# Transformer layer with two gated FFNs and sliding-window plus sparse attention

A Trainium2 kernel in Tile, and a series of changes to it. Each change is traced through the code, then its result is given.

The fp32 operands of the weight products are each split into a high and a low fp16 part, and `mm3` accumulates three products per block in PSUM. Each `ffn` handles its first pair of hidden blocks on its own path and the later ones with a seven-product fast scheme: `joint` issues the products of one job, while `todo` holds the steps that prepare the next weights and the down inputs. While `nc.on` is set, `Plan` records instructions, `Plan.run` orders them by their dependencies and by a model of the tile slots, and then emits them; otherwise each call is emitted at once. Within `manual_schedule` the PE, DVE, ACT and Pool engines keep the emitted order, and the framework adds the semaphores. Tiles share slots by tag, so when all slots of its tag are held, a tile's first write waits until an earlier tile of that tag has had its last access.

## The inputs

The reference program's inputs, by name, type and shape:

~~~text
x: float32 [1, 1024, 1024]
meta_tokens: float32 [16, 1024]
norm_ffn1: float32 [1, 1024]
w_ffn1_gate: float32 [1, 1024, 2816]
w_ffn1_up: float32 [1, 1024, 2816]
w_ffn1_down: float32 [1, 2816, 1024]
norm_mix: float32 [1, 1024]
w_in: float32 [1, 1024, 3780]
sinks: float32 [1, 8]
w_branch_sparse: float32 [1, 512, 1024]
w_branch_swa: float32 [1, 512, 1024]
w_out: float32 [1, 1024, 1024]
norm_ffn2: float32 [1, 1024]
w_ffn2_gate: float32 [1, 1024, 2816]
w_ffn2_up: float32 [1, 1024, 2816]
w_ffn2_down: float32 [1, 2816, 1024]
norm_final: float32 [1024]
~~~

## The kernel

This version passes the check below. Parts that the changes do not touch are left out, as marked.

~~~python
import heapq
import re
from contextlib import ExitStack
import numpy as np
import concourse.bass as bass
import concourse.tile as tile
from concourse import mybir
from concourse._compat import with_exitstack
F16 = mybir.dt.float16
F32 = mybir.dt.float32
I32 = mybir.dt.int32
U16 = mybir.dt.uint16
AF = mybir.ActivationFunctionType
ALU = mybir.AluOpType
P = 128
D = 1024
KD = D // P
SEQ = 1024
META = 16
T = META + SEQ
DFF = 2816
NF = DFF // P
NB = SEQ // P
HD = 64
TOPK = 256
ORDERED = {mybir.EngineType.PE, mybir.EngineType.DVE, mybir.EngineType.Activation, mybir.EngineType.Pool}
NEG = -1e30
MARK = -3e38
EPS = 1e-6
BYTES = {F16: 2, F32: 4, I32: 4, U16: 2}
WS = 256.0
HS = 0.25
HW = (528, 512)
HS0 = (0, 528, 1040)
SUB_ALL = (((0, 272), (272, 528)), ((0, 512),))
SUB_TOK = (((0, 512),), ((0, 512),))
F_GROUPS = ((0, 6), (6, 12), (12, 18), (18, 22))
class View:
    def __init__(self, base, ops, shape, dt):
        self.base, self.ops, self.shape, self.dt = base, ops, tuple(shape), dt
    def _with(self, op, shape, dt=None):
        return View(self.base, self.ops + (op,), shape, dt or self.dt)
    def __getitem__(self, idx):
        ops = self.ops or (("box", idx),)
        shape = np.broadcast_to(np.int8(0), self.shape)[idx].shape
        return View(self.base, ops + (lambda x: x[idx],), shape, self.dt)
    def rearrange(self, pattern, **sizes):
        def groups(text):
            return [(a or b).split() for a, b in re.findall(r"\(([^)]*)\)|(\S+)", text)]
# ... lines 50 to 58 left out
    def bitcast(self, dt):
        n = self.shape[-1] * BYTES[self.dt] // BYTES[dt]
        return self._with(lambda x: x.bitcast(dt), self.shape[:-1] + (n,), dt)
    def to_broadcast(self, shape):
        return self._with(lambda x: x.to_broadcast(shape), shape)
    def box(self):
# ... lines 65 to 69 left out
        for i, n in zip(idx, self.base.shape):
            if isinstance(i, int):
                res.append((i % n, i % n + 1))
            elif isinstance(i, slice) and (i.step in (None, 1)):
                a, b, _ = i.indices(n)
                res.append((a, b))
# ... lines 76 to 78 left out
    def get(self):
        x = self.base.real()
        for op in self.ops:
            if not isinstance(op, tuple):
                x = op(x)
        return x
class Lazy(View):
    def __init__(self, shape, dt, make, key, bufs, whole):
        View.__init__(self, self, (), shape, dt)
        self.make, self.key, self.bufs, self.whole = make, key, bufs, whole
        self.made = None
        self.live = False
        self.seen = []
        self.first = None
        self.uses, self.till = [], 0.0
    def real(self):
        if self.made is None:
            self.made = self.make()
        return self.made
TABLES = {AF.Sqrt: 0, AF.Silu: 1, AF.Exp: 2, AF.Tanh: 2, AF.Sign: 2}
def overlap(a, b):
    return a is None or b is None or all(x0 < y1 and y0 < x1 for (x0, x1), (y0, y1) in zip(a, b))
class Engine:
    def __init__(self, plan, name, real):
        self.__dict__.update(plan=plan, name=name, real=real)
    def __getattr__(self, op):
        return lambda *a, **k: self.plan.add(self, op, a, k)
class Plan:
    def __init__(self, nc, tc):
        self.nc, self.tc, self.on = nc, tc, False
        for name, real in (("tensor", "PE"), ("vector", "DVE"), ("scalar", "ACT"), ("gpsimd", "POOL"), ("sync", "SP")):
            setattr(self, name, Engine(self, real, getattr(nc, name)))
        self.items, self.old = [], []
        self.shift = 0
    def tile(self, pool, shape, dt, tag, name, bufs, psum=False):
        t = Lazy(shape, dt, lambda: pool.tile(shape, dt, tag=tag, name=name, bufs=bufs), (id(pool), tag), bufs, psum)
        if not self.on:
            t.real()
        return t
# ... lines 118 to 148 left out
    def add(self, engine, op, args, kw):
        if not self.on:
            give = lambda x: x.get() if isinstance(x, View) else x
            return getattr(engine.real, op)(*[give(a) for a in args], **{k: give(v) for k, v in kw.items()})
        outs = [a for a in args[:1]] + [kw[k] for k in ("out", "accum_out") if k in kw]
        ins = list(args[1:]) + [v for k, v in kw.items() if k not in ("out", "accum_out")]
        outs = [o for o in outs if isinstance(o, View)]
        ins = [o for o in ins if isinstance(o, View)]
        i = len(self.items)
        busy, done = self.cost(engine.name, op, outs, ins)
        if engine.name == "ACT" and "accum_out" in kw:
            busy, done = busy + 0.1, done + 0.19
        deps, new = set(), []
        for views, write in ((ins, False), (outs, True)):
            for v in views:
                b, box = v.base, v.box()
                for j, other, wrote in b.seen:
                    if (write or wrote) and j != i and (overlap(box, other) or b.whole and not (
                            engine.name == "PE" == self.items[j][0].name)):
                        deps.add(j)
                if write and (box is None or b.whole and engine.name != "PE"):
                    b.seen = []
                b.seen.append((i, box, write))
                if b.first is None:
                    b.first = i
                    if b.made is None:
                        new.append(b)
                    else:
                        self.old.append(b)
                elif b.made is None and b.first != i:
                    deps.add(b.first)
                if b.uses[-1:] != [i]:
                    b.uses.append(i)
        shared = sum(v.shape[1:] != (1,) for v in ins) > 1 and not any(v.base.whole for v in ins)
        self.items.append((engine, op, args, kw, busy, done, deps, new, i + self.shift, shared))
    def start(self):
        self.on = True
    def run(self, keep=(), margin=0.25, early=0.0):
        items, names = self.items, ("PE", "DVE", "ACT", "POOL", "SP")
        count = len(items)
        kept = {id(t.base) for t in keep}
        waits = [0] * count
        users = [[] for _ in range(count)]
        ready = [0.0] * count
        dies = [[] for _ in range(count)]
        queues, free = {}, {}
        tiles = {}
        for i, it in enumerate(items):
            for j in it[6]:
                users[j].append(i)
            waits[i] = len(it[6]) + len(it[7])
            for b in it[7]:
                queues.setdefault(b.key, []).append((i, b))
                free.setdefault(b.key, [-early] * b.bufs)
                tiles[id(b)] = b
        for b in {id(b): b for b in self.old + [t.base for t in keep if t.base.made is not None]}.values():
            if b.key in free and free[b.key]:
                free[b.key].pop()
            tiles[id(b)] = b
        for b in tiles.values():
            if id(b) not in kept:
                b.left = len(b.uses)
                for i in b.uses:
                    dies[i].append(b)
        for q in queues.values():
            q.reverse()
        future = {e: [] for e in names}
        now = {e: [] for e in names}
        clock = dict.fromkeys(names, 0.0)
        clock["SP"] = -early
        wire = [-early]
        pool_till, table = 0.0, None
        order, when = [], [0.0] * count
        def settle(i):
            e = items[i][0].name
            heapq.heappush(future[e], (ready[i], items[i][8], i))
        def grant(key):
            q, f = queues.get(key, ()), free[key]
            while q and f:
                i, b = q.pop()
                t = min(f)
                f.remove(t)
                ready[i] = max(ready[i], t)
                waits[i] -= 1
                if not waits[i]:
                    settle(i)
        for i in range(count):
            if not waits[i]:
                settle(i)
        for key in list(queues):
            grant(key)
        while len(order) < count:
# ... lines 241 to 258 left out
            elif e == "ACT" and len(args) > 2 and args[2] in TABLES:
                if TABLES[args[2]] != table:
                    table = TABLES[args[2]]
                    busy, done = busy + 1.3, done + 1.3
            clock[e] = t + busy
            end = t + done
            if e == "POOL" and op != "tensor_copy":
                pool_till = end
            if e == "SP":
                size = done - 2.2
                wire[0] = max(wire[0], t + 1.5) + size
                end = wire[0] + 1.2
            when[i] = t
            order.append(i)
            for j in users[i]:
                f = items[j][0].name
                lag = 0.04 if f == e else 0.07 + (margin if f == "PE" else 0.0)
                at = t if f == e == "PE" else end + lag
                ready[j] = max(ready[j], at)
                waits[j] -= 1
                if not waits[j]:
                    settle(j)
            for b in dies[i]:
                b.left, b.till = b.left - 1, max(b.till, end + 0.1)
                if b.key in free and not b.left:
                    free[b.key].append(b.till)
                    grant(b.key)
        self.on = False
        self.log = [(when[i], items[i]) for i in order]
        give = lambda x: x.get() if isinstance(x, View) else x
        with self.tc.manual_schedule(engines=ORDERED):
            for i in order:
                engine, op, args, kw = items[i][:4]
                getattr(engine.real, op)(*[give(a) for a in args], **{k: give(v) for k, v in kw.items()})
        for b in tiles.values():
            b.seen, b.first, b.uses, b.till = [], None, [], 0.0
        self.items, self.old = [], []
        return max(clock.values())
def blocks_of(subs):
    out = []
    for c0, c1 in subs:
        if (c1 - c0) % P:
            out.append((c0, c0 + META))
            c0 += META
        while c0 < c1:
            out.append((c0, c0 + P))
            c0 += P
    return out
@with_exitstack
def layer_kernel(ctx: ExitStack, tc: tile.TileContext, xT, gains, wgu1, wd1, win, wvi, wbs, wbw, wout,
                 wgu2, wd2, sinks, rope, m_swa0, m_swa, m_sp0, eye, out):
    nc = Plan(tc.nc, tc)
    cst = ctx.enter_context(tc.tile_pool(name="cst", bufs=1))
    big = ctx.enter_context(tc.tile_pool(name="big", bufs=1))
    dram = ctx.enter_context(tc.tile_pool(name="dram", bufs=1, space=bass.MemoryType.DRAM))
    ph = {}
    def new(pool, shape, dt, tag=None, name=None, bufs=1):
        return nc.tile(pool, shape, dt, tag or name, name, bufs, pool is ph.get("ps"))
    def open_phase(name):
        ph["stack"] = ExitStack()
        ph["sb"] = ph["stack"].enter_context(tc.tile_pool(name="sb" + name, bufs=1))
        ph["ps"] = ph["stack"].enter_context(
            tc.tile_pool(name="ps" + name, bufs=1, space=bass.MemoryType.PSUM))
        ph["mix"] = name == "mix"
    def close_phase():
        ph["stack"].close()
    def hp(shape, dt, name):
        return new(big, shape, dt, tag="hp", name=name, bufs=36)
    def ntmp(name):
        return new(big, [P, 528], F32, tag="nt", name=name, bufs=2)
    def tmp(shape, dt, name):
        return new(big, shape, dt, tag="late", name=name, bufs=8)
    atmp = tmp
    def mcst(shape, dt, name, bufs=1):
        return new(ph["sb"], shape, dt, tag=name, name=name, bufs=bufs)
    def mmps(name):
        return new(ph["ps"], [P, 512], F32, tag="mm", name=name, bufs=3)
    def qkps(name):
        return new(ph["ps"], [P, 512], F32, tag="qk", name=name, bufs=2)
    def trps(name):
        if not ph["mix"]:
            return new(ph["ps"], [P, ph["S"], 512], F32, tag="w", name=name, bufs=8 // ph["S"])[:, 0, :]
        return new(ph["ps"], [P, 512], F32, tag="tr", name=name, bufs=2)
    def small(w, name):
        pool = cst if name.startswith("n_") else ph["sb"]
        return new(pool, [P, w], F32, tag=name, name=name, bufs=2)
    def ptile(name):
        return new(ph["sb"], [P, T], F32, tag="P", name=name, bufs=3)
    open_phase("ffn1")
    ph["S"] = 2
    nc.start()
    h = [[hp([P, HW[x]], F32, "h") for _ in range(KD)] for x in range(2)]
    CUT = 272
    for k in range(KD):
        nc.sync.dma_start(h[0][k][:, :CUT], xT[k][:, :CUT])
    g_all = new(cst, [P, 4, KD], F32, name="g_all")
    nc.sync.dma_start(g_all, gains)
    ident = new(cst, [P, P], F32, name="ident")
    nc.sync.dma_start(ident, eye)
    ones = new(cst, [P, 1], F32, name="ones")
    nc.vector.memset(ones, 1.0)
    def load_raw(src, n):
        st = new(big, [P, 1024], F32, tag="wst", name="wst", bufs=2)
        nc.sync.dma_start(st[:, :n], src)
        return st
    def split_w(sp, st, n):
        nc.scalar.activation(sp[:, 0, :n], st[:, :n], AF.Copy, scale=WS)
        nc.vector.scalar_tensor_tensor(sp[:, 1, :n], st[:, :n], WS, sp[:, 0, :n],
                                       op0=ALU.mult, op1=ALU.subtract)
    def wsp_tile():
        return new(big, [P, 2, 1024], F16, tag="wsp", name="wsp", bufs=4)
    def load_w(src, n, st=None):
        if st is None:
            st = load_raw(src, n)
        sp = wsp_tile()
        nc.shift = -300
        split_w(sp, st, n)
        nc.shift = 0
        return sp
    def mm3(ps, w, wcols, xt, xcols, start, stop):
        nc.tensor.matmul(ps, w[:, 0, wcols], xt[:, 0, xcols], start=start, stop=False)
        nc.tensor.matmul(ps, w[:, 0, wcols], xt[:, 1, xcols], start=False, stop=False)
        nc.tensor.matmul(ps, w[:, 1, wcols], xt[:, 0, xcols], start=False, stop=stop)
    def proj(ps, w, u, c0, c1):
        nk = len(u)
        for k in range(nk):
            mm3(ps, w, slice(k * P, (k + 1) * P), u[k], slice(c0, c1), k == 0, k == nk - 1)
# ... lines 386 to 393 left out
    def new_acc():
        return new(big, [P, 528], F32, tag="acc", name="acc", bufs=2)
# ... lines 396 to 409 left out
    def newton(r, e, a):
        nc.vector.scalar_tensor_tensor(e, r, -0.5, r, op0=ALU.mult, op1=ALU.mult)
        nc.vector.tensor_mul(e, e, a)
        nc.vector.scalar_tensor_tensor(r, e, 1.5, r, op0=ALU.add, op1=ALU.mult)
# ... lines 414 to 424 left out
    def fpage(shape, dt, name):
        return new(ph["sb"], shape, dt, tag="fp", name=name, bufs=19)
    def ftmp(name):
        return new(ph["sb"], [P, 528], F32, tag="ft", name=name, bufs=6)
    def fbtmp(name):
        return new(ph["sb"], [P, 528], F32, tag="fb", name=name, bufs=5)
    def wide(name):
        return new(ph["ps"], [P, ph["S"], 512], F32, tag="w", name=name, bufs=8 // ph["S"])
    def norm_u(r, hs, gi, subs, keep=False, saved=None):
        width = hs[0].shape[1]
        u = [hp([P, 2, width], F16, "u") for _ in range(KD)]
# ... lines 436 to 450 left out
    def ffn(u, rb, hs, gi, wgu, wd, other_half, passes, saved, before_passes):
        S = ph["S"]
# ... lines 453 to 455 left out
        vb = lambda t: t[:, :512].rearrange("p (s w) -> p s w", s=S)
        def split_x(dst, src):
            nc.scalar.activation(dst[:, 0, :], src, AF.Copy)
            nc.vector.tensor_sub(dst[:, 1, :], src, dst[:, 0, :])
# ... lines 460 to 470 left out
        def halves_of(x):
            if x == 0:
                return [(s, s * wa, (s + 1) * wa) for s in range(S)]
            return [(0, 0, 512)]
        def plain(ps, w, tiles, x):
            for s, c0, c1 in halves_of(x):
                proj(ps[:, s, :c1 - c0], w, tiles, c0, c1)
        def pview(ps, x):
            return ps[:, :, :wa] if x == 0 else ps[:, 0:1, :512]
        def tview(t, x):
            return va(t) if x == 0 else t[:, None, :512]
        t_blocks = []
        def plain_pair(f):
            ws = [pre.pop(0) if pre else load_w(wgu[2 * f + i], 1024) for i in range(4)]
            vals = [None] * 4
            for x in range(2):
                if x == 1:
                    weights[0] = wide_weights(*jobs[0][1:3])
                    fetch(1)
                    t_blocks.extend(make_t())
                for i in range(2):
                    pg = wide("pg")
                    plain(pg, ws[2 * i], u[x], x)
                    s = fbtmp("silu")
                    nc.scalar.activation(tview(s, x), pview(pg, x), AF.Silu, scale=1.0 / WS)
                    if (x, i) == (0, 1):
                        other_half()
                    pu = wide("pu")
                    plain(pu, ws[2 * i + 1], u[x], x)
                    nc.vector.scalar_tensor_tensor(tview(s, x), pview(pu, x), HS / WS, tview(s, x),
                                                   op0=ALU.mult, op1=ALU.mult)
                    vals[2 * i + x] = s
            return vals
        def combine(a1, b1, a2, b2, t1):
            nc.gpsimd.tensor_sub(vb(t1), vb(b1), va(a1)[:, :, :wb])
            nc.gpsimd.tensor_sub(vb(b1), vb(b2), vb(b1))
            nc.gpsimd.tensor_sub(va(a1)[:, :, :wb], vb(b2), vb(t1))
            nc.gpsimd.tensor_sub(va(a2), va(a2), va(a1))
            return t1, a1, b1, a2
        WT = (512, S * wa, 512, S * wa)
        def make_t():
            res = [[], [], [], []]
            def gained(t, x, k):
                n = hs[x][k].shape[1]
                nc.vector.scalar_tensor_tensor(t[:, :n], hs[x][k], g_all[:, gi, k:k + 1], rb[x],
                                               op0=ALU.mult, op1=ALU.mult)
                return t
# ... lines 518 to 540 left out
        def sums(s1, s2, s3, s4, a11, a12, a21, a22):
            nc.vector.tensor_add(s1, a21, a22)
            nc.vector.tensor_sub(s2, s1, a11)
            nc.vector.tensor_sub(s3, a11, a21)
            nc.vector.tensor_sub(s4, a12, s2)
        def parts_of(x1, x2, x3, x4, n):
            return (x1, 0), (x1, n), (x2, 0), (x2, n), (x3, 0), (x3, n), (x4, 0)
        def high(sp, st, n):
            nc.scalar.activation(sp[:, 0, :n], st[:, :n], AF.Copy, scale=WS)
        def low(sp, st, n):
            nc.vector.scalar_tensor_tensor(sp[:, 1, :n], st[:, :n], WS, sp[:, 0, :n],
                                           op0=ALU.mult, op1=ALU.subtract)
        def sum_tiles():
            return [new(ph["sb"], [P, 1024], F32, tag="wS", name=n_, bufs=2) for n_ in ("sa", "sb")]
        def late_tiles():
            return (new(ph["sb"], [P, 2, 1024], F16, tag="ws", name="x3", bufs=2),
                    new(ph["sb"], [P, 2, 512], F16, tag="w4", name="x4", bufs=2))
        def wide_weights(src1, src2):
            r1 = load_raw(src1, 1024)
            r2 = load_raw(src2, 1024)
            x1 = wsp_tile()
            split_w(x1, r1, 1024)
            sa, sb = sum_tiles()
            lo, hi = slice(0, 512), slice(512, 1024)
            sums(sb[:, lo], sa[:, lo], sa[:, hi], sb[:, hi], r1[:, lo], r1[:, hi], r2[:, lo], r2[:, hi])
            x2 = wsp_tile()
            split_w(x2, sa, 1024)
            x3, x4 = late_tiles()
            split_w(x3, sb, 1024)
            split_w(x4, r2[:, hi], 512)
            return parts_of(x1, x2, x3, x4, 512)
        weights, fetched = {}, {}
        def fetch(i):
            if i < len(jobs):
                n = 2 * jobs[i][3]
                fetched[i] = [load_raw(src, n) for src in jobs[i][1:3]]
        def prepare(i):
            if i >= len(jobs):
                return []
            n = jobs[i][3]
            lo, hi, both = slice(0, n), slice(n, 2 * n), 2 * n
            r1, r2 = fetched.pop(i)
            x1, x2 = wsp_tile(), wsp_tile()
            sa, sb = sum_tiles()
            x3, x4 = late_tiles()
            weights[i] = parts_of(x1, x2, x3, x4, n)
            one, two = n / 750, n / 420
            v = nc.vector
            return [
                (0, lambda: high(x1, r1, both)),
                (one, lambda: v.tensor_add(sb[:, lo], r2[:, lo], r2[:, hi])),
                (0, lambda: high(x4, r2[:, hi], n)),
                (one, lambda: v.tensor_sub(sa[:, lo], sb[:, lo], r1[:, lo])),
                (one, lambda: v.tensor_sub(sa[:, hi], r1[:, lo], r2[:, lo])),
                (0, lambda: high(x2, sa, both)),
                (one, lambda: v.tensor_sub(sb[:, hi], r1[:, hi], sa[:, lo])),
                (two, lambda: low(x1, r1, both)),
                (one, lambda: low(x4, r2[:, hi], n)),
                (0, lambda: fetch(i + 1)),
                (0, lambda: high(x3, sb, both)),
                (two, lambda: low(x2, sa, both)),
                (two, lambda: low(x3, sb, both)),
            ]
        todo, tail = [], []
        def pump(t):
            while todo and t > 0:
                cost, step = todo.pop(0)
                step()
                t -= cost
        def drain():
            pump(1e9)
        def fast(weights, blocks, order):
            a11, a12, s2, s3, s1, s4, a22 = weights
            b11, b21, b22, t1, t2, t3, t4 = blocks
            what = {"p1": ("pa", a11, b11, wa, wa, True), "p6": ("pb", s2, t2, wa, wa, True),
                    "p7": ("pc", s3, t3, wb, wb, True), "p5": ("pd", s1, t1, wb, wb, True),
                    "c11": ("pa", a12, b21, wa, wa, False), "p74": ("pc", a22, t4, wa, wa, False),
                    "p53": ("pd", s4, b22, wb, wb, False), "p3": ("pb", s4, b22, wb, wb, True)}
            banks = {}
            share = sum(c for c, _ in todo) / len(order)
            for name in order:
                bank, w, tiles, stride, n, start = what[name]
                if bank not in banks:
                    banks[bank] = wide(bank)
                ps = banks[bank]
                product(ps, *w, tiles, stride, n, start, True)
                pump(share)
                yield name, ps[:, :, :n]
            drain()
        UP = ("p1", "p6", "p7", "p5", "c11", "p74", "p53")
        DOWN = ("p1", "p7", "p5", "p6", "c11", "p74", "p53")
        turn = [0]
        def joint(blocks, order):
            i = turn[0]
            turn[0] += 1
            own = prepare(i + 1)
            todo.extend(own[:7] + tail[:4] + own[7:10] + tail[4:] + own[10:])
            tail.clear()
            return fast(weights.pop(i), blocks, order)
        def half_products(m, blocks, first, done):
            make = fbtmp if m else ftmp
            for what, ps in joint(blocks, UP):
                if what == "p1":
                    base = fbtmp("base")
                    nc.scalar.activation(va(base), ps, AF.Copy)
                elif what == "p6":
                    nc.vector.tensor_add(va(base), ps, va(base))
                elif what == "c11":
                    first(ps)
                elif what == "p7":
                    c22 = make("c22")
                    nc.vector.tensor_add(vb(c22), ps, va(base)[:, :, :wb])
                elif what == "p5":
                    nc.vector.tensor_add(vb(c22), ps, vb(c22))
                    done(3, c22, vb(c22))
                elif what == "p74":
                    c21 = make("c21")
                    nc.vector.tensor_add(va(c21), ps, va(base))
                    done(2, c21, va(c21))
                else:
                    c12 = va(base)[:, :, :wb]
                    nc.vector.tensor_add(c12, ps, c12)
                    done(1, base, c12)
        def urgent(steps):
            for step in steps:
                nc.shift = -200
                yield step
                nc.shift = 0
        def first_products(m, blocks, first, done):
            for what, ps in urgent(joint(blocks, FIRST)):
                if what == "p1":
                    base = fbtmp("base")
                    nc.scalar.activation(va(base), ps, AF.Copy)
                elif what == "p3":
                    c12 = ftmp("c12")
                    nc.scalar.activation(vb(c12), ps, AF.Copy)
                elif what == "c11":
                    first(ps)
                elif what == "p7":
                    c22 = ftmp("c22")
                    nc.vector.tensor_add(vb(c22), ps, va(base)[:, :, :wb])
                elif what == "p5":
                    nc.vector.tensor_add(vb(c22), ps, vb(c22))
                    nc.vector.tensor_add(vb(c12), ps, vb(c12))
                elif what == "p6":
                    nc.vector.tensor_add(vb(c22), ps[:, :, :wb], vb(c22))
                    done(3, c22, vb(c22))
                    nc.vector.tensor_add(va(base), ps, va(base))
                    nc.vector.tensor_add(vb(c12), va(base)[:, :, :wb], vb(c12))
                    done(1, c12, vb(c12))
                else:
                    c21 = ftmp("c21")
                    nc.vector.tensor_add(va(c21), ps, va(base))
                    done(2, c21, va(c21))
        def gate_part(blocks):
            gates = [None] * 4
            def first(ps):
                t = ftmp("g11")
                nc.scalar.activation(va(t), ps, AF.Silu, scale=1.0 / WS)
                gates[0] = (t, va(t))
            def done(i, t, v):
                if i == 1:
                    c = ftmp("g12")
                    nc.scalar.activation(vb(c), v, AF.Silu, scale=1.0 / WS)
                    gates[1] = (c, vb(c))
                else:
                    nc.scalar.activation(v, v, AF.Silu, scale=1.0 / WS)
                    gates[i] = (t, v)
            half_products(0, blocks, first, done)
            return gates
        def up_part(blocks, gates):
            def done(i, v):
                g = gates[i][1]
                nc.vector.scalar_tensor_tensor(g, v, HS / WS, g, op0=ALU.mult, op1=ALU.mult)
            half_products(1, blocks, lambda ps: done(0, ps), lambda i, t, v: done(i, v))
            return [g[0] for g in gates]
        def add_down(d, x, ps, w, src=None):
            hv = va(hs[0][d])[:, :, :w] if x == 0 else vb(hs[1][d])
            nc.vector.scalar_tensor_tensor(hv, ps, DS, hv, op0=ALU.mult, op1=ALU.add)
        DS = 0.5 / (HS * WS)
        def fast_down(d, blocks):
            for what, ps in joint(blocks, DOWN):
                if what == "p1":
# ... lines 724 to 755 left out
        def first_pair():
# ... lines 757 to 771 left out
            def nblocks(s):
                x, c0, c1 = sl[s]
                return blocks_of(((c0, c1),))
# ... lines 775 to 799 left out
            def weight(i):
                split_w(sp[i], raws[i], 1024)
# ... lines 802 to 836 left out
            matmuls(2, order)
            r1, r2 = load_raw(jobs[0][1], 1024), load_raw(jobs[0][2], 1024)
            x1a, x1b = (fpage([P, 2, 512], F16, "x1") for _ in range(2))
            x2 = wsp_tile()
            sa, sb = sum_tiles()
            x3, x4 = late_tiles()
            lo, hi = slice(0, 512), slice(512, 1024)
            weights[0] = ((x1a, 0), (x1b, 0)) + parts_of(x2, x2, x3, x4, 512)[2:]
            for x1, half in ((x1a, lo), (x1b, hi)):
                high(x1, r1[:, half], 512), low(x1, r1[:, half], 512)
            sums(sb[:, lo], sa[:, lo], sa[:, hi], sb[:, hi], r1[:, lo], r1[:, hi], r2[:, lo], r2[:, hi])
            for dst, t, n in ((x3, sb, 1024), (x2, sa, 1024), (x4, r2[:, hi], 512)):
                high(dst, t, n), low(dst, t, n)
            tb = [[None] * 4 for _ in range(4)]
            for i in range(4):
                t1 = ftmp("t1")
                a1, b1, a2, b2 = un[0][i], un[1][i], un[0][i + 4], un[1][i + 4]
                nc.vector.tensor_sub(vb(t1), vb(b1), va(a1)[:, :, :wb])
                nc.vector.tensor_sub(vb(b1), vb(b2), vb(b1))
                nc.vector.tensor_sub(va(a1)[:, :, :wb], vb(b2), vb(t1))
                nc.vector.tensor_sub(va(a2), va(a2), va(a1))
                for j, t in enumerate((t1, a1, b1, a2)):
                    tb[j][i] = fpage([P, 2, WT[j]], F16, "tb")
                for j, t in ((0, t1), (2, b1), (1, a1), (3, a2)):
                    split_x(tb[j][i], t[:, :WT[j]])
            fetch(1)
            return vals, u, tb
        def first_gate(blocks):
            gates = [None] * 4
            def first(ps):
                t = ftmp("g11")
                nc.scalar.activation(va(t), ps, AF.Silu, scale=1.0 / WS)
                gates[0] = (t, va(t))
            def done(i, t, v):
                nc.scalar.activation(v, v, AF.Silu, scale=1.0 / WS)
                gates[i] = (t, v)
            first_products(0, blocks, first, done)
            return gates
        FIRST = ("p1", "p3", "c11", "p7", "p5", "p6", "p74")
        parts = [gate_part]
        if u is None:
            vals, u, t_blocks = first_pair()
            parts = [first_gate]
        else:
            vals = plain_pair(0)
            parts = [first_gate]
        blocks = (u[0][:4], u[0][4:], u[1][4:]) + tuple(t_blocks)
        with tc.manual_schedule(engines=ORDERED):
            for f0, f1 in F_GROUPS:
                last = f1 == NF
                made[0] = 0
                hid = []
                down = [[] for _ in range(7)]
                for f in range(f0, f1, 2):
                    if f:
                        vals = up_part(blocks, gates)
                    for i, c in enumerate((vals[0], vals[2], vals[3])):
                        split_later(down[i], c, i // 2)
                    if last:
                        extra = []
                        split_later(extra, vals[1], 1)
                        hid += [[down[0][-1], extra[0]], [down[1][-1], down[2][-1]]]
                        if f == NF - 2:
                            drain()
                    else:
                        spare = (ftmp if f == 0 else fbtmp)("t1")
                        quads = vals
                        todo.append((0, lambda: combine(*quads, spare)))
                        for i, t in ((0, spare), (2, vals[1]), (1, vals[0]), (3, vals[2])):
                            split_later(down[3 + i], t, i % 2 ^ 1, tail)
                    if f < NF - 2:
                        gates = (parts.pop() if parts else gate_part)(blocks)
                        if nc.on:
                            nc.run(keep=hs[0] + hs[1] + u[0] + u[1][4:] + sum(t_blocks, []) + [ident, ones, g_all]
                                   + [t for t, _ in gates] + [t for t, _ in weights[1]] + fetched[2]
                                   + sum(down, []))
                if not last:
                    for d in range(0, KD, 2):
                        fast_down(d, down)
        before_passes()
        ready = None
        for x, subs, done in passes:
            c0, c1 = subs[0][0], subs[-1][1]
            full = c1 - c0 == hs[x][0].shape[1]
            acc = new_acc()
            for d in range(KD):
                nd = (f1 - f0) * P
                w = load_w(wd[d // 2][:, 2 * f0 * P + d % 2 * nd:2 * f0 * P + (d % 2 + 1) * nd], nd)
                if ph["mix"]:
                    for a, b in subs:
                        ps = mmps("pdn")[:, :b - a]
                        proj(ps, w, [t[x] for t in hid], a, b)
                        hv = hs[x][d][:, a:b]
                        nc.vector.scalar_tensor_tensor(hv, ps, DS, hv, op0=ALU.mult, op1=ALU.add)
                    square_into(d, hs[x][d], acc)
                    if d == 0:
                        warm = small(1, "n_warm")
                        nc.scalar.activation(warm, acc[:, :1], AF.Sqrt)
                    if ready and d == 0:
                        r = norm_stats(*ready[:2])
                    if ready and d == 1:
                        ready[2](r)
                    continue
                ps = wide("pdn")
# ... lines 941 to 968 left out
    def mix_norm(x, r):
        u2.append(norm_u(r, h[x], 1, SUB_ALL[x]))
        for k in range(KD):
            nc.sync.dma_start(hsp[k][:, HS0[x]:HS0[x + 1]], h[x][k])
    def to_mix():
        close_phase()
        open_phase("mix")
        nc.start()
# ... lines 977 to 993 left out
    nc.vector.tensor_scalar(snk8, snk, 8.0, None, op0=ALU.mult)
    def rope_split(w1, w2, x, subs):
        ys = [tmp([P, 2, 528], F16, "ry") for _ in range(2)]
        o = subs[0][0]
        for c0, c1 in subs:
            w = c1 - c0
            p1 = mmps("rp1")
            proj(p1[:, :w], w1, u2[x], c0, c1)
            p2 = mmps("rp2")
            proj(p2[:, :w], w2, u2[x], c0, c1)
            for y, a, b, op in ((ys[0], p1, p2, ALU.subtract), (ys[1], p2, p1, ALU.add)):
                t1 = tmp([P, 528], F32, "rt1")
                t2 = tmp([P, 528], F32, "rt2")
                nc.vector.tensor_mul(t1[:, :w], a[:, :w], cos[x][:, c0:c1])
                nc.vector.tensor_mul(t2[:, :w], b[:, :w], sin[x][:, c0:c1])
                nc.gpsimd.tensor_tensor(out=t1[:, :w], in0=t1[:, :w], in1=t2[:, :w], op=op)
                nc.scalar.activation(y[:, 0, c0 - o:c1 - o], t1[:, :w], AF.Copy)
                nc.gpsimd.tensor_sub(y[:, 1, c0 - o:c1 - o], t1[:, :w], y[:, 0, c0 - o:c1 - o])
        return ys
    def stack_q(ys, qt):
# ... lines 1014 to 1017 left out
        for i in range(2):
            nc.sync.dma_start(qt[i], rows[:, 2 * i:2 * i + 2, :])
    def stack_k(ys, kts, w):
        scr = new(dram, [2, P, 2, w], F16, tag=f"kscr{w}", name="kscr")
        for half in range(2):
            nc.sync.dma_start(scr[half], ys[half][:, :, :w])
        rows = scr.rearrange("h (p j) l t -> (h p) j l t", j=4)
        for j in range(4):
            for dup in range(2):
                nc.sync.dma_start(kts[j][64 * dup:64 * dup + 64, :, :w], rows[:, j])
    def q_half(w1, w2, x):
        qt = [hp([P, 2, 512], F16, "q") for _ in range(2)]
        c0 = META if x == 0 else 0
        stack_q(rope_split(w1, w2, x, ((c0, c0 + 512),)), qt)
        return qt
    kt = [[hp([P, 2, HW[x]], F16, "k") for _ in range(4)] for x in range(2)]
    qi, qs, qa = [], [], []
    VW = 196
    vt = mcst([P, 2, NB + 1, 192], F16, "vt")
    wi = mcst([P, NB, 4], F32, "wi")
    wn = mcst([P, NB, 4], F32, "wn")
    def k_half(x):
        w1, w2 = load_w(win[0], 1024), load_w(win[1], 1024)
        stack_k(rope_split(w1, w2, x, SUB_ALL[x]), kt[x], HW[x])
    def q_groups(xs, first, n):
        res = [[] for _ in xs]
        for g in range(n):
            w1 = load_w(win[first + 2 * g], 1024)
            w2 = load_w(win[first + 2 * g + 1], 1024)
            for lst, x in zip(res, xs):
                lst.append(q_half(w1, w2, x))
        return res
    def v_half(x):
        wv = [load_w(wvi[:, :5 * VW], 5 * VW), load_w(wvi[:, 5 * VW:], 3 * VW)]
        for j in (range(5) if x == 0 else range(5, NB + 1)):
            c0 = 0 if j == 0 else META + P * (j - 1) - HS0[x]
            m = META if j == 0 else P
            ps = qkps("pv_t")
            n = 0
            for k in range(KD):
                w, kk = (wv[0], k) if k < 5 else (wv[1], k - 5)
                for a, b in ((0, 0), (1, 0), (0, 1)):
                    nc.tensor.matmul(ps[:m, :VW], u2[x][k][:, a, c0:c0 + m], w[:, b, kk * VW:(kk + 1) * VW],
                                     start=n == 0, stop=n == 3 * KD - 1)
                    n += 1
            nc.scalar.activation(vt[:m, 0, j, :], ps[:m, :192], AF.Copy, scale=1.0 / WS)
            nc.vector.scalar_tensor_tensor(vt[:m, 1, j, :], ps[:m, :192], 1.0 / WS, vt[:m, 0, j, :],
                                           op0=ALU.mult, op1=ALU.subtract)
            if j:
                nc.vector.tensor_scalar(wi[:, j - 1, :], ps[:, 192:196], 1.0 / (16 * WS), None, op0=ALU.mult)
# ... lines 1068 to 1070 left out
    def by_drop(b):
        return P * (b + 1) + META - TOPK < TOPK
# ... lines 1073 to 1079 left out
    def pieces(w):
        n = -(-w // 512)
        step = -(-w // (n * 16)) * 16
        return [(c, min(w, c + step)) for c in range(0, w, step)]
# ... lines 1084 to 1091 left out
    KA, KI, KS = 0, 1, 2
# ... lines 1093 to 1127 left out
        def st(name, dt=I32, bufs=1):
            return mcst([P, n], dt, nm + name, bufs)
# ... lines 1130 to 1198 left out
    def mm_pv(ps, pt, po, v, start, stop=False):
        for n, (a, c) in enumerate(((0, 0), (1, 0), (0, 1))):
            nc.tensor.matmul(ps, pt[:, a, po:po + P], v[c], start=start and n == 0, stop=stop and n == 2,
                             skip_group_check=True)
# ... lines 1203 to 1213 left out
    def pttile(name):
        return new(ph["sb"], [P, 2, 1024], F16, tag="PT", name=name, bufs=2)
# ... lines 1216 to 1266 left out
    def meta_pv(pv, pm, vm):
        pmt = mcst([P, 2, P], F16, "pmt")
        transposed([pm.rearrange("p h m -> p (h m)")], pmt, 0)
        mm_pv(pv, pmt, 0, (vm[:, 0, :], vm[:, 1, :]), False, stop=True)
# ... lines 1271 to 1302 left out
    def new_oT():
        return new(ph["sb"], [P, 2, 4, 512], F16, tag="oT", name="oT", bufs=3)
# ... lines 1305 to 1323 left out
        def scores(bs):
            for b in bs:
                if b:
                    score(b)
# ... lines 1328 to 1373 left out
    def ffn2_norm(x, acc):
        u, rb = norm_u(norm_stats(acc, SUB_TOK[x]), h2[x], 2, SUB_TOK[x], keep=True, saved=saved2 if x else None)
        u3.append(u)
        rb3.append(rb)
# ... lines 1378 to 1434 left out
    def last_pass(x, c0, c1):
        return x, ((c0, c1),), lambda r: write_out(x, c0, c1, r)
# ... lines 1437 to 1444 left out
    def chunks(w):
        kin, n = w.shape
        return np.ascontiguousarray(w.reshape(kin // P, P, n // P, P).transpose(2, 1, 0, 3)).reshape(
            n // P, P, kin)
# ... lines 1449 to 1452 left out
    def gu(n):
        s = np.stack([chunks(a[f"w_ffn{n}_gate"][0]), chunks(a[f"w_ffn{n}_up"][0])], axis=1)
        return np.ascontiguousarray(s.reshape(2 * NF, P, D))
# ... lines 1456 to 1469 left out
    def halves(heads):
        return [np.stack([x[:, 32 * i:32 * i + 32] for x in heads], axis=2).reshape(D, P) for i in range(2)]
    def heads(x, lo, hi):
        return [x[:, HD * i:HD * (i + 1)] for i in range(lo, hi)]
# ... lines 1474 to 1498 left out
_ORDER = ["xT", "gains", "wgu1", "wd1", "win", "wvi", "wbs", "wbw", "wout", "wgu2", "wd2", "sinks", "rope",
          "m_swa0", "m_swa", "m_sp0", "eye"]
def kernel(**inputs):
# ... lines 1502 to 1506 left out
    for name in _ORDER:
        arr = np.ascontiguousarray(r[name])
        arrays[f"in_{name}_dram"] = arr
        args.append(nc.dram_tensor(f"in_{name}_dram", arr.shape, mybir.dt.from_np(arr.dtype),
                                   kind="ExternalInput").ap())
    args.append(nc.dram_tensor("out_0_dram", (D, SEQ), F32, kind="ExternalOutput").ap())
# ... lines 1513 to 1518 left out
~~~

## The check

Each version is built for the chip and then run in the instruction-level simulator with its race detector on. The run must end, and the outputs must be finite and agree with the reference within bounds. A version can fail by a data race (a PSUM bank conflict among them), a semaphore race, a deadlock, NaN or inf, wrong values, a read of memory that it has not written, or a refusal by the build. The simulator fills memory that was never written with NaN and refuses most reads of bytes that still belong to an earlier tile. Tile gives a tile its slot at its first write; tiles of one tag take their slots in the order in which the code first writes them, while other ready work may be reordered; a deadlock over slots is found when the kernel is built.

## Change 1, to the kernel above

~~~diff
--- before.py
+++ after.py
@@ -851,10 +851,7 @@
             for i in range(4):
                 t1 = ftmp("t1")
                 a1, b1, a2, b2 = un[0][i], un[1][i], un[0][i + 4], un[1][i + 4]
-                nc.vector.tensor_sub(vb(t1), vb(b1), va(a1)[:, :, :wb])
-                nc.vector.tensor_sub(vb(b1), vb(b2), vb(b1))
-                nc.vector.tensor_sub(va(a1)[:, :, :wb], vb(b2), vb(t1))
-                nc.vector.tensor_sub(va(a2), va(a2), va(a1))
+                combine(a1, b1, a2, b2, t1)
                 for j, t in enumerate((t1, a1, b1, a2)):
                     tb[j][i] = fpage([P, 2, WT[j]], F16, "tb")
                 for j, t in ((0, t1), (2, b1), (1, a1), (3, a2)):
~~~

This change replaces the four `nc.vector.tensor_sub` calls in `first_pair` with a call to `combine`, which issues the same four subtractions on `nc.gpsimd`. Two things are to be checked: whether every operand that `combine` receives (`t1` and the `un` tiles) lies in memory that engine can reach, and whether each `split_x` reads `t1`, `b1`, `a1` and `a2` only after their last `combine` write.

`t1` comes from `ftmp`, whose pool is `ph["sb"]`, so it lies in SBUF. The replaced lines settle the `un` tiles: `vb(b2), vb(b1)` are two members of `un[1]`, `va(a2), va(a1)` two members of `un[0]`, and each pair feeds one `nc.vector.tensor_sub`. The Trainium skill's page "PSUM — Partial Sum Buffer" states that VectorE reads a second PSUM input as zeros, so lists of PSUM tiles could not have given right values. GpSimd, which has no PSUM access, reaches all operands.

`combine` holds the same four subtractions in the same order, and its last writes are `t1`, `b1`, `a1`, `a2` in turn. `nc.start()` precedes `first_pair` and `nc.run` follows it, so `Plan.add` enters each write in `b.seen`. The `split_x` reads of `t[:, :WT[j]]` come later and overlap those boxes, so the writes become their `deps`.

That test singles out only `PE`. Moving the work to `POOL` leaves dependencies, tiles and slot queues the same, readers are emitted behind their writers, and the framework adds the cross-engine semaphores.

Verdict: it passes the check.

Result: the version passed the check.

## Change 2, to the kernel above

~~~diff
--- before.py
+++ after.py
@@ -879,7 +879,6 @@
             parts = [first_gate]
         else:
             vals = plain_pair(0)
-            parts = [first_gate]
         blocks = (u[0][:4], u[0][4:], u[1][4:]) + tuple(t_blocks)
         with tc.manual_schedule(engines=ORDERED):
             for f0, f1 in F_GROUPS:
~~~

This change removes `parts = [first_gate]` from the `else` branch, so an `ffn` that starts with `plain_pair` runs `gate_part` for its first gate. Two things are to be checked: whether the `ft` and `fb` slots cover all tiles live while `gate_part` runs beside `vals` and `spare`, and whether in the `UP` order every use of `base` precedes its overwrite by `p53`.

`parts = [gate_part]` stands before the branch, so `parts.pop()` now yields `gate_part`. The four `vals` of `plain_pair` are `fbtmp` tiles, and `base` is the fifth of five `fb` slots. With `f == 0`, `spare` is an `ftmp`. `half_products(0, ...)` has `make = ftmp`, so `c22`, `g11`, `c21` and `g12` bring `ft` to five of six; `first_gate` also took one `fb` tile and four `ft` tiles. The `combine` and `split_later` steps for `vals` and `spare` go through `todo` and `tail`, and `drain()` empties them before `gate_part` ends, ahead of the next `fb` requests.

In `UP`, `p1` writes `base` and `p6` adds to it. `p7` reads it for `c22`, and `p74` reads it for `c21`. `p53` comes last and overwrites `c12 = va(base)[:, :, :wb]`, which `done(1, base, c12)` then reads. These additions are all on `nc.vector` in this order.

The sums agree as well: `p53` accumulates `s4` times `b22` onto `p5` in bank `pd`, where `first_products` added `p3` and `p5` separately. All four entries of `gates` are set.

Verdict: it passes the check.

Result: the version passed the check.

## Change 3, to the kernel above

~~~diff
--- before.py
+++ after.py
@@ -367,6 +367,22 @@
                                        op0=ALU.mult, op1=ALU.subtract)
     def wsp_tile():
         return new(big, [P, 2, 1024], F16, tag="wsp", name="wsp", bufs=4)
+    ready = {}
+    def load_ready(m):
+        sp = wsp_tile()
+        nc.sync.dma_start(sp, ready[m])
+        return sp
+    def chores():
+        for m in range(12):
+            raw = new(ph["sb"], [P, 1024], F32, tag="wS", name="raw", bufs=2)
+            yield [(0, lambda: nc.sync.dma_start(raw, win[m]))]
+            sp = new(ph["sb"], [P, 2, 1024], F16, tag="wS", name="pre", bufs=2)
+            ready[m] = new(dram, [P, 2, 1024], F16, name=f"wready{m}")
+            yield [(0, lambda: nc.scalar.activation(sp[:, 0, :], raw, AF.Copy, scale=WS)),
+                   (1.2, lambda: nc.vector.scalar_tensor_tensor(sp[:, 1, :], raw, WS, sp[:, 0, :],
+                                                                op0=ALU.mult, op1=ALU.subtract)),
+                   (0, lambda: nc.sync.dma_start(ready[m], sp))]
+    chore = chores()
     def load_w(src, n, st=None):
         if st is None:
             st = load_raw(src, n)
@@ -569,14 +585,22 @@
             split_w(x3, sb, 1024)
             split_w(x4, r2[:, hi], 512)
             return parts_of(x1, x2, x3, x4, 512)
-        weights, fetched = {}, {}
+        weights, fetched, ready_w = {}, {}, []
+        F0 = F_GROUPS[-1][0]
+        ND = (NF - F0) * P
+        def pair_src(j):
+            return wd[j][:, 2 * F0 * P:2 * F0 * P + 2 * ND]
         def fetch(i):
-            if i < len(jobs):
+            if i == len(jobs):
+                fetched[i] = [load_raw(pair_src(d), 2 * ND) for d in range(2)]
+            elif i < len(jobs):
                 n = 2 * jobs[i][3]
                 fetched[i] = [load_raw(src, n) for src in jobs[i][1:3]]
         def prepare(i):
-            if i >= len(jobs):
-                return []
+            if i == len(jobs):
+                ready_w.extend(wsp_tile() for _ in range(2))
+                return [(0, lambda op=op, x=x, r=r: op(x, r, 2 * ND)) for x, r in zip(ready_w, fetched.pop(i))
+                        for op in (high, low)]
             n = jobs[i][3]
             lo, hi, both = slice(0, n), slice(n, 2 * n), 2 * n
             r1, r2 = fetched.pop(i)
@@ -630,11 +654,19 @@
         UP = ("p1", "p6", "p7", "p5", "c11", "p74", "p53")
         DOWN = ("p1", "p7", "p5", "p6", "c11", "p74", "p53")
         turn = [0]
+        def ranked(step):
+            def go():
+                was, nc.shift = nc.shift, -300
+                step()
+                nc.shift = was
+            return go
         def joint(blocks, order):
             i = turn[0]
             turn[0] += 1
-            own = prepare(i + 1)
+            own = [(c, ranked(step)) for c, step in prepare(i + 1)]
             todo.extend(own[:7] + tail[:4] + own[7:10] + tail[4:] + own[10:])
+            if gi == 0 and not nc.on and i % 1 == 0:
+                todo.extend(next(chore, []))
             tail.clear()
             return fast(weights.pop(i), blocks, order)
         def half_products(m, blocks, first, done):
@@ -920,8 +952,9 @@
             full = c1 - c0 == hs[x][0].shape[1]
             acc = new_acc()
             for d in range(KD):
-                nd = (f1 - f0) * P
-                w = load_w(wd[d // 2][:, 2 * f0 * P + d % 2 * nd:2 * f0 * P + (d % 2 + 1) * nd], nd)
+                if d % 2 == 0:
+                    pair = ready_w.pop(0) if ready_w else load_w(pair_src(d // 2), 2 * ND)
+                w = pair[:, :, d % 2 * ND:(d % 2 + 1) * ND]
                 if ph["mix"]:
                     for a, b in subs:
                         ps = mmps("pdn")[:, :b - a]
@@ -1037,13 +1070,12 @@
     wi = mcst([P, NB, 4], F32, "wi")
     wn = mcst([P, NB, 4], F32, "wn")
     def k_half(x):
-        w1, w2 = load_w(win[0], 1024), load_w(win[1], 1024)
+        w1, w2 = load_ready(0), load_ready(1)
         stack_k(rope_split(w1, w2, x, SUB_ALL[x]), kt[x], HW[x])
     def q_groups(xs, first, n):
         res = [[] for _ in xs]
         for g in range(n):
-            w1 = load_w(win[first + 2 * g], 1024)
-            w2 = load_w(win[first + 2 * g + 1], 1024)
+            w1, w2 = load_ready(first + 2 * g), load_ready(first + 2 * g + 1)
             for lst, x in zip(res, xs):
                 lst.append(q_half(w1, w2, x))
         return res
~~~

This change splits the `win` weights during the first `ffn` through `wS` tiles into DRAM tiles `ready[m]`, reads them back with `load_ready`, and loads the final down weights in pairs. Two things are to be checked: whether `raw`, `pre`, `sa` and `sb` can share two `wS` slots in the written order, and whether every `ready[m]` is written before `load_ready` reads it.

Tag `wS` has `bufs=2`, and `raw`, `pre`, `sa` and `sb` all use it. The first `joint` runs with `nc.on` set. The second one appends only the load of `raw` to the end of `todo`, so `raw` takes a slot once the `sa` or `sb` of that call has had its last reader. Its readers, an activation and a `scalar_tensor_tensor`, come with the next `next(chore, [])`, again behind everything from `prepare`.

In that third `joint`, `tensor_add(sb[:, lo], ...)` takes the second slot. `tensor_sub(sa[:, lo], ...)` then needs a third: `raw` and `sb` hold both. `raw` is freed only by its two readers. The one on DVE is emitted after the `sa` subtraction, and the one on ACT after `high(x2, sa, both)`, which reads `sa`. Both engines keep the emitted order, so `sa` waits for `raw` and `raw` waits behind `sa`. `sb`, `r1` and `r2` still have readers behind that point, so the `fetch` loads wait for both `wst` slots as well.

No `ready[m]` is ever stored, so the order against `load_ready` is not reached. The build finds a slot deadlock.

Verdict: it deadlocks.

Result: the version deadlocked.

~~~text
DeadlockException: Deadlock detected!
Tile wst_1384 (needed by I-1385, InstDMACopy from kernel.py::152) is waiting for a slot of tag 'wst' (without tag= or offset=, a tile's tag is its name) of pool 'big' (bufs=2); all of that tag's slots are held by wst_1126, wst_1128.
Tile sa_1224 (needed by I-1295, InstTensorTensor from kernel.py::152) is waiting for a slot of tag 'wS' of pool 'sbffn1' (bufs=2); all of that tag's slots are held by raw_1011, sb_1225.
If the tiles on a line above must be live at the same time, raise bufs= for their tag or give some of them another tag.
  line 1545, in kernel: with tile.TileContext(nc) as tc:
~~~

## Change 4, to the kernel above

~~~diff
--- before.py
+++ after.py
@@ -367,6 +367,33 @@
                                        op0=ALU.mult, op1=ALU.subtract)
     def wsp_tile():
         return new(big, [P, 2, 1024], F16, tag="wsp", name="wsp", bufs=4)
+    ready = {}
+    def load_ready(m):
+        sp = wsp_tile()
+        nc.sync.dma_start(sp, ready[m])
+        return sp
+    def chores():
+        def fetch(c):
+            raw = new(big, [P, 528], F32, tag="acc", name="raw", bufs=2)
+            return raw, (0, lambda: nc.sync.dma_start(raw[:, :512], win[c // 2][:, c % 2 * 512:c % 2 * 512 + 512]))
+        def split(c, raw):
+            sp = new(big, [P, 2, 528], F16, tag="acc", name="pre", bufs=2)
+            if c % 2 == 0:
+                ready[c // 2] = new(dram, [P, 2, 1024], F16, name=f"wready{c // 2}")
+            dst = ready[c // 2][:, :, c % 2 * 512:c % 2 * 512 + 512]
+            return [(0, lambda: nc.scalar.activation(sp[:, 0, :512], raw[:, :512], AF.Copy, scale=WS)),
+                    (0.7, lambda: nc.vector.scalar_tensor_tensor(sp[:, 1, :512], raw[:, :512], WS, sp[:, 0, :512],
+                                                                 op0=ALU.mult, op1=ALU.subtract)),
+                    (0, lambda: nc.sync.dma_start(dst, sp[:, :, :512]))]
+        raw, step = fetch(0)
+        yield [step]
+        for c in range(24):
+            done = split(c, raw)
+            if c < 23:
+                raw, step = fetch(c + 1)
+                done.append(step)
+            yield done
+    chore = chores()
     def load_w(src, n, st=None):
         if st is None:
             st = load_raw(src, n)
@@ -569,14 +596,22 @@
             split_w(x3, sb, 1024)
             split_w(x4, r2[:, hi], 512)
             return parts_of(x1, x2, x3, x4, 512)
-        weights, fetched = {}, {}
+        weights, fetched, ready_w = {}, {}, []
+        F0 = F_GROUPS[-1][0]
+        ND = (NF - F0) * P
+        def pair_src(j):
+            return wd[j][:, 2 * F0 * P:2 * F0 * P + 2 * ND]
         def fetch(i):
-            if i < len(jobs):
+            if i == len(jobs):
+                fetched[i] = [load_raw(pair_src(d), 2 * ND) for d in range(2)]
+            elif i < len(jobs):
                 n = 2 * jobs[i][3]
                 fetched[i] = [load_raw(src, n) for src in jobs[i][1:3]]
         def prepare(i):
-            if i >= len(jobs):
-                return []
+            if i == len(jobs):
+                ready_w.extend(wsp_tile() for _ in range(2))
+                return [(0, lambda op=op, x=x, r=r: op(x, r, 2 * ND)) for x, r in zip(ready_w, fetched.pop(i))
+                        for op in (high, low)]
             n = jobs[i][3]
             lo, hi, both = slice(0, n), slice(n, 2 * n), 2 * n
             r1, r2 = fetched.pop(i)
@@ -630,11 +665,19 @@
         UP = ("p1", "p6", "p7", "p5", "c11", "p74", "p53")
         DOWN = ("p1", "p7", "p5", "p6", "c11", "p74", "p53")
         turn = [0]
+        def ranked(step):
+            def go():
+                was, nc.shift = nc.shift, -300
+                step()
+                nc.shift = was
+            return go
         def joint(blocks, order):
             i = turn[0]
             turn[0] += 1
-            own = prepare(i + 1)
+            own = [(c, ranked(step)) for c, step in prepare(i + 1)]
             todo.extend(own[:7] + tail[:4] + own[7:10] + tail[4:] + own[10:])
+            if gi == 0 and not nc.on and i % 1 == 0:
+                todo.extend(next(chore, []))
             tail.clear()
             return fast(weights.pop(i), blocks, order)
         def half_products(m, blocks, first, done):
@@ -920,8 +963,9 @@
             full = c1 - c0 == hs[x][0].shape[1]
             acc = new_acc()
             for d in range(KD):
-                nd = (f1 - f0) * P
-                w = load_w(wd[d // 2][:, 2 * f0 * P + d % 2 * nd:2 * f0 * P + (d % 2 + 1) * nd], nd)
+                if d % 2 == 0:
+                    pair = ready_w.pop(0) if ready_w else load_w(pair_src(d // 2), 2 * ND)
+                w = pair[:, :, d % 2 * ND:(d % 2 + 1) * ND]
                 if ph["mix"]:
                     for a, b in subs:
                         ps = mmps("pdn")[:, :b - a]
@@ -1037,13 +1081,12 @@
     wi = mcst([P, NB, 4], F32, "wi")
     wn = mcst([P, NB, 4], F32, "wn")
     def k_half(x):
-        w1, w2 = load_w(win[0], 1024), load_w(win[1], 1024)
+        w1, w2 = load_ready(0), load_ready(1)
         stack_k(rope_split(w1, w2, x, SUB_ALL[x]), kt[x], HW[x])
     def q_groups(xs, first, n):
         res = [[] for _ in xs]
         for g in range(n):
-            w1 = load_w(win[first + 2 * g], 1024)
-            w2 = load_w(win[first + 2 * g + 1], 1024)
+            w1, w2 = load_ready(first + 2 * g), load_ready(first + 2 * g + 1)
             for lst, x in zip(res, xs):
                 lst.append(q_half(w1, w2, x))
         return res
~~~

This change splits the `win` weights in half-width chunks through `acc` tiles into DRAM tiles `ready[m]`, reads them back with `load_ready`, and loads the final down weights in pairs. Two things are to be checked: whether `raw`, `pre` and the `new_acc` tiles get their two `acc` slots in the written order, and whether `chore` fills every `ready[m]` before `load_ready` reads it.

For chunk `c` the steps run as activation, subtraction, store of `pre`, load of the next `raw`. First writes of `acc` therefore alternate: `raw`, `pre`, `raw`, `pre`. With two slots, each tile needs the one two places back. A new `raw` needs the old one, whose two readers were just emitted; a new `pre` needs the old one, whose store went out one `joint` earlier. Every wait points backwards in emitted order. The norms' `new_acc` tiles are spent before `blocks` exists, and those of the passes come after the loop.

`chores` yields 25 times. `joint` is called 32 times: 10 gates, 10 ups, 12 downs. The first has `nc.on` set, which leaves 31, and `drain()` finishes each. The 24 chunks carry `win[0]` to `win[11]`, two 512-column halves each, into DRAM tiles with their own tags. `k_half` and `q_groups` need `u2`, which `mix_norm` fills after the loop, and the framework makes each read wait for both stores.

`pair_src` covers the same 1024 columns from 4608, and two `ready_w` tiles beside the last job's two make four `wsp`.

Verdict: it passes the check.

Result: the version passed the check.

## Change 5, to the kernel above

~~~diff
--- before.py
+++ after.py
@@ -661,13 +661,8 @@
                     c12 = va(base)[:, :, :wb]
                     nc.vector.tensor_add(c12, ps, c12)
                     done(1, base, c12)
-        def urgent(steps):
-            for step in steps:
-                nc.shift = -200
-                yield step
-                nc.shift = 0
         def first_products(m, blocks, first, done):
-            for what, ps in urgent(joint(blocks, FIRST)):
+            for what, ps in joint(blocks, FIRST):
                 if what == "p1":
                     base = fbtmp("base")
                     nc.scalar.activation(va(base), ps, AF.Copy)
~~~

This change removes `urgent`, so the instructions in the body of `first_products` are planned with `nc.shift` at 0 instead of -200. Two things are to be checked: whether the order `Plan.run` now produces lets every `ft`, `fb`, `fp` and `w` slot be released before its next tile needs it, and whether each PSUM bank is read before a later product accumulates into it.

`nc.shift` enters `Plan.add` only as `i + self.shift`, part of the heap key that `settle` pushes. The items, `deps`, tiles and per-tag queues are the same at 0 as at -200. An item is settled only when `waits[i]` is 0, `grant` serves each tag in code order of first use, and placing one item never takes a slot or dependency from another. Whether all items can be placed therefore does not depend on the key, and the kernel above places them all. A slot returns only when `b.left` is 0, and every other use depends on `b.first`. In any resulting order, each first write comes after the last use of the tile whose slot it takes.

In `FIRST`, `c11` reuses `pa` after `p1`, `p6` reuses `pb` after `p3`, and `p74` reuses `pc` after `p7`. `fast` yields each result before it issues the next product, so the reads of `p1`, `p3` and `p7` enter `b.seen` first. PSUM tiles have `b.whole`, so a later PE write depends on every earlier ACT or DVE read. `pd` serves only `p5`. Each bank is read before it is written again.

Verdict: it passes the check.

Result: the version passed the check.

## Change 6, on top of change 4

~~~diff
--- before.py
+++ after.py
@@ -963,9 +963,8 @@
             full = c1 - c0 == hs[x][0].shape[1]
             acc = new_acc()
             for d in range(KD):
-                if d % 2 == 0:
-                    pair = ready_w.pop(0) if ready_w else load_w(pair_src(d // 2), 2 * ND)
-                w = pair[:, :, d % 2 * ND:(d % 2 + 1) * ND]
+                nd = (f1 - f0) * P
+                w = load_w(wd[d // 2][:, 2 * f0 * P + d % 2 * nd:2 * f0 * P + (d % 2 + 1) * nd], nd)
                 if ph["mix"]:
                     for a, b in subs:
                         ps = mmps("pdn")[:, :b - a]
~~~

This change makes the passes load each final down weight with its own `load_w` again, while `prepare` still fills the two `ready_w` tiles. Two things are to be checked: whether the `wsp` slots of the unread `ready_w` tiles become free for the `load_w` tiles that follow, and whether each `wd` slice and `nd` give `proj` the columns for its `d`.

`prepare(len(jobs))` takes two `wsp` tiles into `ready_w` and gives each a `high` on ACT and a `low` on DVE. With the last job's two tiles that makes four of four slots. `drain()` emits these writes before the last `joint` ends. A tile is released after all its accessors; these two have no reader but their own `low`, so their slots return once the two writes are done. They read the `wst` tiles from `fetched.pop(i)`, which are freed too. No planned item touches `ready_w`, so `Plan.run` does not count it in `self.old`, and the accessors all precede the `load_w` tiles.

After the loop `f0, f1` is `(18, 22)`, so `nd` is 512 and the slice of `wd[d // 2]` starts at 4608 plus `d % 2` times 512. These are the two halves of `pair_src(d // 2)` in the version it starts from. `hid` got two entries at `f` 18 and two at 20, so `proj` runs `k` from 0 to 3 and reads columns 0 to 511 of both levels, exactly those that `split_w` wrote. Each `d` gets its own weight.

Verdict: it passes the check.

Result: the version passed the check.

## Change 7, on top of change 4

~~~diff
--- before.py
+++ after.py
@@ -1086,7 +1086,8 @@
     def q_groups(xs, first, n):
         res = [[] for _ in xs]
         for g in range(n):
-            w1, w2 = load_ready(first + 2 * g), load_ready(first + 2 * g + 1)
+            w1 = load_w(win[first + 2 * g], 1024)
+            w2 = load_w(win[first + 2 * g + 1], 1024)
             for lst, x in zip(res, xs):
                 lst.append(q_half(w1, w2, x))
         return res
~~~

This change makes `q_groups` load and split its weights from `win` with `load_w`, while `chores` still writes all of `ready` and `k_half` still uses `load_ready`. Two things are to be checked: whether the `wst` and `wsp` slots serve the `load_w` calls in the written order, and whether the `ready` tiles that now have no reader leave the build and the run valid.

`load_w` takes one `wst` tile, whose only readers are the two instructions of `split_w`, and one `wsp` tile. The third `wst` in a row needs the first, whose readers stand earlier in the code. A group holds two of four `wsp` slots, and their last readers are the `proj` matmuls that `q_half` issues for each `x` before the group ends, so the pair of `wsp` tiles two places later needs only this group's tiles. `k_half` also takes two `wsp` tiles and reads them in its own `rope_split`. `to_mix` calls `nc.start()`, so `Plan.run` orders this phase: it grants each tag in code order and returns a slot when `b.left` is 0. Every slot is freed by items that precede its next user.

`ready[2]` to `ready[11]` now have no reader. Each has its own tag through its name `wready{m}`, and no tile waits for its release. `pre` is freed by the store that reads it, and nothing that reads `ready` takes part in that, so `acc` keeps alternating. Chunks 0 to 3 fill `ready[0]` and `ready[1]` during the first `ffn`, and `k_half` still reads them after both stores.

Verdict: it passes the check.

Result: the version passed the check.
